# A change to a kernel

A Trainium2 kernel in raw Bass. Each change is traced through the code before it is run; then its result is given, and at the end why.

## The inputs

From the reference program:

~~~python
D_MODEL = 1024
BATCH = 1
SEQ = 1024
DEPTH = 2
DEC_BATCH = 8
DEC_SEQ = 1
PAST_LEN = 256
PAGE_SIZE = 128
MLSTM_HEADS = 4
MLSTM_DV = D_MODEL // 2 // MLSTM_HEADS
MLSTM_DK = MLSTM_DV // 2
MLSTM_CHUNK = 128
FOX_HEADS = 8
FOX_DH = D_MODEL // 2 // FOX_HEADS
Q_BLOCK = 128
RWKV_DH = 64
RWKV_HEADS = D_MODEL // RWKV_DH
RWKV_DECAY_RANK = 64
RWKV_A_RANK = 64
RWKV_G_RANK = 128
FFN_HIDDEN = -(-8 * D_MODEL // (3 * 256)) * 256
EPS = 1e-6
GN_EPS = 64e-5
IN_SIZES = (MLSTM_HEADS * MLSTM_DK, MLSTM_HEADS * MLSTM_DK, MLSTM_HEADS * MLSTM_DV, MLSTM_HEADS * MLSTM_DV,
            MLSTM_HEADS, MLSTM_HEADS, FOX_HEADS * FOX_DH, FOX_HEADS * FOX_DH, FOX_HEADS * FOX_DH, FOX_HEADS)
IN_COLS = sum(IN_SIZES)
MIX_WIDTH = MLSTM_HEADS * MLSTM_DV + FOX_HEADS * FOX_DH
kernel_name = 'mlstm_fox_rwkv7_hybrid_step'
~~~

The reference program's inputs, by name, type and shape:

~~~text
x_prompt: float32 [1, 1024, 1024]
x_sample: float32 [8, 1, 1024]
cache_fox_k: float32 [1, 20, 128, 8, 64]
cache_fox_v: float32 [1, 20, 128, 8, 64]
cache_fox_lf: float32 [1, 20, 128, 8]
state_mlstm_c: float32 [1, 8, 4, 64, 128]
state_mlstm_n: float32 [1, 8, 4, 64]
state_mlstm_m: float32 [1, 8, 4]
state_rwkv_s: float32 [1, 8, 16, 64, 64]
state_rwkv_shift: float32 [1, 8, 1024]
page_table: int32 [8, 2]
norm_g: float32 [2, 4, 1024]
hyb_w_in: float32 [1, 1024, 3088]
mlstm_i_bias: float32 [1, 4]
mlstm_f_bias: float32 [1, 4]
mlstm_out_g: float32 [1, 512]
fox_f_bias: float32 [1, 8]
hyb_w_out: float32 [1, 1024, 1024]
rwkv_mix: float32 [1, 6, 1024]
rwkv_w_r: float32 [1, 1024, 1024]
rwkv_w_k: float32 [1, 1024, 1024]
rwkv_w_v: float32 [1, 1024, 1024]
rwkv_w_o: float32 [1, 1024, 1024]
rwkv_w0: float32 [1, 1024]
rwkv_w1: float32 [1, 1024, 64]
rwkv_w2: float32 [1, 64, 1024]
rwkv_a0: float32 [1, 1024]
rwkv_a1: float32 [1, 1024, 64]
rwkv_a2: float32 [1, 64, 1024]
rwkv_g1: float32 [1, 1024, 128]
rwkv_g2: float32 [1, 128, 1024]
rwkv_k_k: float32 [1, 1024]
rwkv_k_a: float32 [1, 1024]
rwkv_r_k: float32 [1, 16, 64]
rwkv_ln_w: float32 [1, 1024]
rwkv_ln_b: float32 [1, 1024]
ffn_w_gate: float32 [2, 1024, 2816]
ffn_w_up: float32 [2, 1024, 2816]
ffn_w_down: float32 [2, 2816, 1024]
~~~

## The kernel

This version passes the check below. Parts that the changes do not touch are left out, as marked.

~~~python
import math
from contextlib import ExitStack
import numpy as np
import concourse.bass as bass
from concourse import mybir
F32 = mybir.dt.float32
F32R = mybir.dt.float32r
I32 = mybir.dt.int32
ALU = mybir.AluOpType
ACT = mybir.ActivationFunctionType
AX = mybir.AxisListType
P = 128
D = 1024
TP = 1024
NS = 8
T = TP + NS
KT = D // P
NCH = 3
CH = T // NCH
# ... lines 20 to 23 left out
HT = HID // P
# ... lines 25 to 32 left out
START = 1
LN2 = math.log(2.0)
class Steps:
    def __init__(self, sem, names):
        self.sem, self.names = sem, list(names)
# ... lines 38 to 41 left out
    def chain(self, eng, ins, name, n=None):
        ins.then_inc(self.sem, 1)
        eng.wait_ge(self.sem, (self[name] if n is None else self.of(name, n)) + START)
class Order:
    def __init__(self, sem, names, ahead, first, end, items):
        self.sem, self.value, self.done = sem, {}, 0
        for k in range(first, end):
            for name, stage in (x.split(":") for x in names.split()):
                if 0 <= k + ahead[stage] < items:
                    self.value[name, k + ahead[stage]] = len(self.value) + 1
    def of(self, name, n):
        return self.value[name, n] + START
    def turn(self, name, n):
        self.done += 1
        assert self.value[name, n] == self.done, (name, n)
        return 1
def decoder_step(nc, io):
    with ExitStack() as ctx:
        cursor = [(nc.sbuf_base + 31) // 32 * 32]
        def take(n_bytes):
            a = cursor[0]
            cursor[0] += (n_bytes + 31) // 32 * 32
            assert cursor[0] <= nc.sbuf_usable_end, ("SBUF is full", cursor[0])
            return a
        def sb(name, shape, dt=F32):
            return nc.alloc_sbuf_tensor_at(name, shape, dt, offset=take(4 * int(np.prod(shape[1:]))))
        sems = []
        def sem(name):
            sems.append(ctx.enter_context(nc.semaphore(name)))
            return sems[-1]
        def start(eng, part):
            for s in sems[part::5]:
                eng.sem_inc(s, START)
        def dram(name, shape):
# ... lines 76 to 82 stand in the diff
        slots["w_lo"] = take(2 * KT * P * 4)
        w_hi, w_lo = (nc.alloc_sbuf_tensor_at(n, [P, 2, KT, P], F32R, offset=slots[n]) for n in ("w_hi", "w_lo"))
        vecs = sb("vecs", [P, 172])
        cst = sb("cst", [P, 4])
        EPS_C, ONE_C, SHIFT_C, GN_C = (cst[:, i:i + 1] for i in range(4))
        SIZE = {"hl": 2 * KT * T * 4, "o": KT * T * 4, "h": KT * T * 4, "s": 5 * T * 4}
        base = {r: take(n) for r, n in SIZE.items()}
        small = [take(544), 544]
        def at(region, name, shape, offset, dt=F32):
            n = 4 * int(np.prod(shape[1:]))
            assert offset % 32 == 0 and offset + n <= SIZE[region], (name, offset, n, SIZE[region])
            return nc.alloc_sbuf_tensor_at(name, shape, dt, offset=base[region] + offset)
        def tiny(name, shape, dt=F32):
# ... lines 96 to 99 left out
            return nc.alloc_sbuf_tensor_at(name, shape, dt, offset=small[0] - n)
        VEC, column = {}, 0
        for name, n in (("norm_g", 64), ("rwkv_mix", 48), ("rwkv_w0", 8), ("rwkv_a0", 8), ("rwkv_k_k", 8),
# ... lines 103 to 106 left out
        def vec(name, k):
            return vecs[:, VEC[name] + k:VEC[name] + k + 1]
        ROW = T * 4
        act_hi = at("hl", "act_hi", [P, KT, T], 0, F32R)
        act_lo = at("hl", "act_lo", [P, KT, T], KT * ROW, F32R)
        oT = at("o", "oT", [P, KT, T], 0)
# ... lines 113 to 115 left out
        hf = at("s", "hf", [P, 2, T], 0)
# ... lines 117 to 120 left out
        stage = at("s", "stage", [P, 2, T], 3 * ROW)
        PS = ctx.enter_context(nc.psum_tensor("PS", [P, 8, 512], F32))
        def chunks(ap):
            return ap.rearrange("p (c n) -> p c n", c=NCH)
        def banks(u):
            return PS[:, 3 * u:3 * u + 3, 0:CH]
        proj = dram("proj", [24 * P, T])
        w_loaded = [sem("w_loaded0"), sem("w_loaded1")]
        w_hi_done = sem("w_hi_done")
        w_turn = sem("w_turn")
        w_split = [sem("w_split0"), sem("w_split1")]
        psum_full = [sem("psum_full0"), sem("psum_full1")]
        psum_free = [sem("psum_free0"), sem("psum_free1")]
        act_ready = sem("act_ready")
        hf_ready, hi_ready = sem("hf_ready"), sem("hi_ready")
        sq_ready, sq_used, ss_ready, ln_ready, rstd_ready = (
            sem(s) for s in ("sq_ready", "sq_used", "ss_ready", "ln_ready", "rstd_ready"))
        x_ready = sem("x_ready")
        o_ready = sem("o_ready")
        stored = [sem("stored0"), sem("stored1")]
# ... lines 141 to 146 left out
        plan = {}
        def step(name, n0, n1):
            plan[name] = tuple(used)
            used[0] += n0
            used[1] += n1
        step("gates", 1, 0)
# ... lines 153 to 160 stand in the diff
        step("ffn1", 8 * HGROUPS + HREST + 4, 8 * HGROUPS + HREST + 4)
        step("end", 0, 0)
        w_in = io["hyb_w_in"][0].rearrange("(k p) n -> p k n", p=P)
        w_out = io["hyb_w_out"][0].rearrange("(k p) n -> p k n", p=P)
        C_MI, C_MF, C_FQ, C_FF = 1536, 1540, 1544, 3080
        def setup_gpsimd(pool):
            pool.memset(w_raw[:, :, :, :], 0.0).then_inc(setup_done, 1)
# ... lines 168 to 174 left out
        x_in = at("o", "x_in", [P, NT, D], 0)
        xs_in = at("s", "xs_in", [NS, D], 0)
        vec_in = at("s", "vec_in", [P, 2, P], ROW)
# ... lines 178 to 180 left out
        def load_x_sync(sp):
# ... lines 182 to 185 left out
            for name, shape in (("norm_g", "l i (k p) -> (l i k) p"), ("rwkv_mix", "o i (k p) -> (o i k) p"),
# ... lines 187 to 213 left out
        def load_x_scalar(act):
            for t in range(NT):
                act.wait_ge(xt_full[0], t + 1 + START)
                x_copy(nc.scalar.copy, 0, t).then_inc(xt_free[0], 1)
            act.wait_ge(xt_full[0], NT + 1 + START)
            nc.scalar.copy(xT[:, :, TP:T], PS[:, 0, 0:KT * NS].rearrange("p (k n) -> p k n", k=KT)).then_inc(xt_free[0], 1)
# ... lines 220 to 226 left out
        def sum_ready(eng, n):
            if n in SUMMED_ON_TENSOR:
                eng.wait_ge(sq_used, KT * (n + 1) + START)
            else:
                eng.wait_ge(ss_ready, sum(x not in SUMMED_ON_TENSOR for x in range(n + 1)) + START)
        def squares(n, k):
            return (acc, lnv)[k % 2][:, :] if n in SUMMED_ON_TENSOR else sq[:, k % 2, :]
        def square_scalar(act, n, k, src):
# ... lines 235 to 237 left out
            return nc.scalar.activation(squares(n, k) if len(src.shape) == 2 else chunks(squares(n, k)), src, ACT.Square).then_inc(sq_ready, 1)
        def rstd_scalar(act, n):
# ... lines 240 to 243 left out
            nc.scalar.activation(chunks(lnv[:, :]), banks(0), ACT.Ln, bias=EPS_C, scale=1.0 / D).then_inc(ln_ready, 1)
# ... lines 245 to 251 left out
        def sum_vector(dve, n, k):
# ... lines 253 to 256 left out
            else:
                dve.wait_ge(sq_used, g + START)
                nc.vector.tensor_tensor(acc[:, :], acc[:, :], sq[:, k % 2, :], ALU.add).then_inc(sq_used, 1)
# ... lines 260 to 262 left out
        def stats_tensor(pe, n):
            if n in SUMMED_ON_TENSOR:
                pe.wait_ge(ln_ready, n + START)
                for k in range(KT):
                    pe.wait_ge(sq_ready, KT * n + k + 1 + START)
                    for c in range(NCH):
                        mm = nc.tensor.matmul(PS[:, c, 0:CH], ones[:, :], squares(n, k)[:, CH * c:CH * c + CH], start=(k == 0), stop=(k == KT - 1))
# ... lines 270 to 272 left out
            for c in range(NCH):
                mm = nc.tensor.matmul(PS[:, c, 0:CH], ones[:, :], acc[:, CH * c:CH * c + CH], start=True, stop=True)
            mm.then_inc(ss_ready, 1)
        def made(r):
            return r - (r > 1) - (r > 9)
        def split_vector(dve, r, make):
            for k in range(KT + 1):
                if k < KT:
                    if k >= 2:
                        dve.wait_ge(act_ready, KT * r + k - 1 + START)
                    make(k).then_inc(hf_ready, 1)
                if k >= 1:
                    dve.wait_ge(hf_ready, KT * made(r) + k + START)
                    dve.wait_ge(hi_ready, KT * r + k + START)
                    nc.vector.tensor_tensor(act_lo[:, k - 1, :], hf[:, (k - 1) % 2, :],
                                            act_hi[:, k - 1, :].bitcast(F32), ALU.subtract).then_inc(act_ready, 1)
        def split_scalar(act, r):
            for k in range(KT):
                act.wait_ge(hf_ready, KT * made(r) + k + 1 + START)
                nc.scalar.copy(act_hi[:, k, :], hf[:, k % 2, :]).then_inc(hi_ready, 1)
        def normed(dve, n):
            dve.wait_ge(rstd_ready, n + 1 + START)
            dve.wait_ge(gain_in, 1 + START)
            return lambda k: nc.vector.scalar_tensor_tensor(hf[:, k % 2, :], xT[:, k, :], gains[:, n, k:k + 1],
                                                            rstd[:, :], ALU.mult, ALU.mult)
# ... lines 298 to 303 stand in the diff
                        dve.wait_ge(x_ready, KT * m + k - 1 + START)
                    nc.vector.scalar_tensor_tensor(hf[:, k % 2, :], oT[:, k, :], gains[:, n, k:k + 1], rstd[:, :],
                                                   ALU.mult, ALU.mult).then_inc(add_t, 1)
                if k >= 1:
                    dve.wait_ge(add_t, KT * m + k + START)
                    nc.vector.tensor_tensor(xT[:, k - 1, :], xT[:, k - 1, :], hf[:, (k - 1) % 2, :],
                                            ALU.add).then_inc(x_ready, 1)
        def load_w(sp, u, k, src, dst=None):
            sp.wait_ge(w_split[u], k + START)
            sp.dma_start(w_raw[:, u, 0:src.shape[1], :] if dst is None else dst, src).then_inc(w_loaded[u], 16)
        def split_w(pool, u, k, kts, hi_count):
            pool.wait_ge(w_loaded[u], 16 * (k + 1) + START)
            pool.wait_ge(psum_full[u], k + START)
            pool.sem_inc(w_turn, 1)
            nc.gpsimd.tensor_copy(w_hi[:, u, 0:kts, :], w_raw[:, u, 0:kts, :]).then_inc(w_hi_done, 1)
            pool.wait_ge(w_hi_done, hi_count + START)
            nc.gpsimd.tensor_tensor(w_lo[:, u, 0:kts, :], w_raw[:, u, 0:kts, :],
                                    w_hi[:, u, 0:kts, :].bitcast(F32), ALU.subtract).then_inc(w_split[u], 1)
        def split_pairs(pool, name, pairs, kts, k_off=0):
            k0, k1 = plan[name][0] + k_off, plan[name][1] + k_off
            with pool.Fori(0, pairs) as i:
                split_w(pool, 0, k0 + i, kts, k0 + k1 + 2 * i + 1)
                split_w(pool, 1, k1 + i, kts, k0 + k1 + 2 * i + 2)
        def tile_products(pe, u, k, hi, lo, kts, ready, ready_base):
            pe.wait_ge(w_split[u], k + 1 + START)
            pe.wait_ge(psum_free[u], k + START)
            for kt in range(kts):
                pe.wait_ge(ready, ready_base + kt + 1 + START)
                for part, (w, x) in enumerate(((w_hi, hi), (w_hi, lo), (w_lo, hi))):
                    for c in range(NCH):
                        mm = nc.tensor.matmul(PS[:, 3 * u + c, 0:CH], w[:, u, kt, :], x[:, kt, CH * c:CH * c + CH],
                                              start=(kt == 0 and part == 0), stop=(kt == kts - 1 and part == 2))
            mm.then_inc(psum_full[u], 1)
        def gemm_tensor(pe, name, pairs, r, k_off=0):
            k0, k1 = plan[name][0] + k_off, plan[name][1] + k_off
            with pe.Fori(0, pairs) as i:
                tile_products(pe, 0, k0 + i, act_hi, act_lo, KT, act_ready, KT * r)
                tile_products(pe, 1, k1 + i, act_hi, act_lo, KT, act_ready, KT * r)
        def load_pairs(sp, name, pairs, w, c0=0, k_off=0):
            k0, k1 = plan[name][0] + k_off, plan[name][1] + k_off
            with sp.Fori(0, pairs) as i:
                load_w(sp, 0, k0 + i, w[:, :, bass.ds(i * (2 * P) + c0, P)])
                load_w(sp, 1, k1 + i, w[:, :, bass.ds(i * (2 * P) + (c0 + P), P)])
        def store_scalar(act, name, pairs, dst, row0, s0, func=ACT.Copy, k_off=0):
            k0, k1 = plan[name][0] + k_off, plan[name][1] + k_off
            with act.Fori(0, pairs) as i:
                for u, k in ((0, k0), (1, k1)):
                    act.wait_ge(psum_full[u], k + i + 1 + START)
                    act.wait_ge(stored[u], (i + s0) * 16 + START)
                    nc.scalar.activation(chunks(stage[:, u, :]), banks(u), func).then_inc(psum_free[u], 1)
                    act.wait_ge(psum_free[u], k + i + 1 + START)
                    act.dma_start(dst[bass.ds(i * (2 * P) + (row0 + P * u), P), :], stage[:, u, :]).then_inc(stored[u], 16)
        def keep_scalar(act, name, n, r):
            act.wait_ge(act_ready, KT * (r + 1) + START)
            for j in range(KT):
                u = j % 2
                k = plan[name][u] + j // 2
                act.wait_ge(psum_full[u], k + 1 + START)
                square_scalar(act, n, j, banks(u))
                nc.scalar.copy(chunks(oT[:, j, :]), banks(u)).then_inc(psum_free[u], 1)
# ... lines 364 to 371 left out
        def ffn_sync(sp, l):
            name = f"ffn{l}"
            k0, k1 = plan[name]
# ... lines 375 to 383 left out
        def ffn_gpsimd(pool, l):
            k0, k1 = plan[f"ffn{l}"]
# ... lines 386 to 391 left out
        def ffn_tensor(pe, l, r):
            k0, k1 = plan[f"ffn{l}"]
# ... lines 394 to 401 left out
        def ffn_scalar(act, l, n):
            k0, k1 = plan[f"ffn{l}"]
            h0 = l * HT
            def body(g, count):
                with act.Fori(0, count) as i:
                    act.wait_ge(psum_full[0], g * 8 + (i + (k0 + 1)) + START)
                    act.wait_ge(hid_ready, g * HG + (i + h0) + START)
                    nc.scalar.activation(chunks(sg[:, :]), banks(0), ACT.Silu).then_inc(psum_free[0], 1)
                    act.wait_ge(psum_free[1], g * 8 + (i + (k1 + 1)) + START)
                    nc.scalar.copy(hid_hi[:, bass.ds(i, 1), :], hf[:, 0:1, :]).then_inc(hid_hi_ready, 1)
            ffn_groups(act, body)
            act.wait_ge(hid_ready, (l + 1) * HT + START)
            for j in range(KT):
                act.wait_ge(psum_free[j % 2], HGROUPS * 8 + (k0, k1)[j % 2] + HREST + j // 2 + 1 + START)
                square_scalar(act, n, j, oT[:, j, :])
            rstd_scalar(act, n)
        def ffn_vector(dve, l, m, norm):
            k0, k1 = plan[f"ffn{l}"]
            h0 = l * HT
            dve.wait_ge(act_ready, KT * (m + 1) + START)
            nc.vector.memset(oT[:, :, :], 0.0).then_inc(o_zero, 1)
            dve.wait_ge(o_zero, l + 1 + START)
            def body(g, n):
                with dve.Fori(0, n) as i:
                    dve.wait_ge(psum_free[0], g * 8 + (i + (k0 + 1)) + START)
                    dve.wait_ge(psum_full[1], g * 8 + (i + (k1 + 1)) + START)
                    nc.vector.tensor_tensor(chunks(hf[:, 0, :]), banks(1), chunks(sg[:, :]), ALU.mult).then_inc(psum_free[1], 1)
                    dve.wait_ge(hid_hi_ready, g * HG + (i + (h0 + 1)) + START)
                    nc.vector.tensor_tensor(hid_lo[:, bass.ds(i, 1), :], hf[:, 0:1, :],
                                            hid_hi[:, bass.ds(i, 1), :].bitcast(F32), ALU.subtract).then_inc(hid_ready, 1)
                if n == HREST:
                    return
                with dve.Fori(0, KT // 2) as i:
                    for u, k in ((0, k0), (1, k1)):
                        dve.wait_ge(psum_full[u], g * 8 + (i + (k + n + 1)) + START)
                        tile = oT[:, bass.ds(2 * i + u, 1), :].rearrange("p o (c n) -> p (o c) n", c=NCH)
                        nc.vector.tensor_tensor(tile, banks(u), tile, ALU.add).then_inc(psum_free[u], 1)
# ... lines 439 to 507 left out
        def gates_scalar(act):
            row = lambda ap: ap.rearrange("p (c n) -> p c n", c=NCH)
# ... lines 510 to 560 left out
        def gate_tile(t):
# ... lines 562 to 564 left out
            row = 512 * (i % 3) + P * (i // 3)
# ... lines 566 to 635 left out
        d_page = [nc.alloc_sbuf_tensor_at(f"d_page{i}", [P, FH * DH], F32, offset=slots["w_hi" if i < 4 else "w_lo"] + 2048 * (i % 4)) for i in range(8)]
# ... lines 637 to 785 left out
        def hybrid_sync(sp):
            def weights(t):
                u, k, c, row = gate_tile(t)
# ... lines 789 to 816 left out
        def hybrid_gpsimd(pool):
            by = lambda ap: ap.rearrange("p (c n) -> p c n", c=NT)
            for t in range(2):
                u, k, _, _ = gate_tile(t)
                split_w(pool, u, k, KT, t + 2)
            for g in range(SLOTS):
                if g % KT == 0 and 1 <= g // KT and g // KT + 1 < GT:
                    u, k, _, _ = gate_tile(g // KT + 1)
# ... lines 825 to 841 left out
        def hybrid_tensor(pe):
# ... lines 843 to 882 left out
            for t in range(GT):
                u, k, _, _ = gate_tile(t)
# ... lines 885 to 910 left out
        def hybrid_scalar(act):
            for g in range(SLOTS):
# ... lines 913 to 949 left out
                if g % KT == KT - 1:
                    u, k, _, row = gate_tile(t)
# ... lines 952 to 1006 left out
        FSTEPS = FP * NT
# ... lines 1008 to 1028 left out
        def fox_tensor_names(j):
            b, p = j % NT, j // NT
            names = [f"Q{j + 1}"] if j + 1 < FSTEPS else []
            chunks = turn_chunks(j) if j < FSTEPS else []
# ... lines 1033 to 1039 left out
        def fox_scalar_names(j):
            b, p = j % NT, j // NT
            chunks = turn_chunks(j) if j < FSTEPS else []
# ... lines 1043 to 1050 left out
        def fox_vector_names(j):
            chunks = turn_chunks(j) if j < FSTEPS else []
# ... lines 1053 to 1163 left out
        def fox_tensor(pe):
# ... lines 1165 to 1265 left out
            for j in range(FSTEPS + 1):
# ... lines 1267 to 1269 left out
                chunks = turn_chunks(j) if j < FSTEPS else []
# ... lines 1271 to 1286 left out
        def fox_scalar(act):
            def keep_kv(p, n, h):
                name = f"{n}{p}.{h}"
                dst = (fx_vt if n == "v" else fx_kt)[p % 2]
# ... lines 1291 to 1314 left out
            def sample(j):
# ... lines 1316 to 1320 left out
                if j == 24:
                    act.wait_ge(FV.sem, FV["dneg"] + START)
                    nc.scalar.activation(d_pr[:, :], d_st[:, :], ACT.Exp, bias=d_max[:, :], accum_out=d_sumw[:, :]).then_inc(FA.sem, 1)
                if j == 26:
                    act.wait_ge(FT.sem, FT["DP"] + START)
                    nc.scalar.copy(d_pt[:, :, :].rearrange("p n b -> p (n b)"), PS[:, ring_bank("DP"), 0:2 * BF]).then_inc(FA.sem, 1)
                if j in (28, 31):
# ... lines 1328 to 1330 left out
                    for e in range(2):
                        nc.scalar.copy(d_of[64 * e:64 * e + 64, :, 4 * h:4 * h + 4], out[64 * e:64 * e + 64, :, 4 * h:4 * h + 4, e]).then_inc(FA.sem, 1)
# ... lines 1333 to 1336 left out
            for j in range(FSTEPS + 1):
                p, b = j // NT, j % NT
                chunks = turn_chunks(j) if j < FSTEPS else []
# ... lines 1340 to 1346 left out
                if j and j % 4 == 0:
# ... lines 1348 to 1351 left out
                    nc.scalar.copy(fx_rb[:, :], PS[:, ring_bank(f"R{i}"), :]).then_inc(FA.sem, 1)
# ... lines 1353 to 1356 left out
        def fox_vector(dve):
            reduce = nc.vector.tensor_tensor_reduce
            def least(j, e):
# ... lines 1360 to 1368 left out
                first = 3.0e38
                if b:
                    reduce(out[:, 0:w], both[:, 0:w], fx_F[x][:, e, 0:w], 1.0, 3.0e38, ALU.add, ALU.min, fx_part[:, j, e:e + 1]).then_inc(FV.sem, 1)
                    dve.wait_ge(FV.sem, FV[f"part{j}.{e}"] + START)
                    first = fx_part[:, j, e:e + 1]
                reduce(out[:, w:w + P], both[:, w:w + P], fx_Fd[x][:, e, b, :], 1.0, first, ALU.add, ALU.min, fx_min[:, j, e:e + 1]).then_inc(FV.sem, 1)
# ... lines 1375 to 1434 left out
        def mix_sync(sp, n, src, pieces):
            for i in pieces:
                sp.dma_start(oT[:, 2 * i:2 * i + 2, :], src.rearrange("(k p) t -> p k t", p=P)[:, 2 * i:2 * i + 2, :]).then_inc(mix_in[i], 16)
        def mix_split_scalar(act, r, n):
            for k in range(KT):
                act.wait_ge(mix_in[k // 2], 16 * n + 16 + START)
                nc.scalar.copy(act_hi[:, k, :], oT[:, k, :]).then_inc(hi_ready, 1)
        def mix_split_vector(dve, r, n):
            for k in range(KT):
                dve.wait_ge(mix_in[k // 2], 16 * n + 16 + START)
                dve.wait_ge(hi_ready, KT * r + k + 1 + START)
                nc.vector.tensor_tensor(act_lo[:, k, :], oT[:, k, :], act_hi[:, k, :].bitcast(F32), ALU.subtract).then_inc(act_ready, 1)
        def out_weights(sp, name, w, pairs):
            k0, k1 = plan[name]
            for i in pairs:
                for u, k in ((0, k0 + i), (1, k1 + i)):
                    load_w(sp, u, k, w[:, :, P * (2 * i + u):P * (2 * i + u) + P])
        xx = at("h", "xx", [P, KT, T], 0)
        sh_in = at("hl", "sh_in", [NS, D], 0)
        sh_out = at("s", "sh_out", [NS + 1, D], 2 * ROW)
        lora = at("s", "lora", [P, T], 2 * ROW)
        rw = dram("rw", [6 * D, T])
        RW = {n: i * D for i, n in enumerate("rkvsag")}
# ... lines 1458 to 1474 stand in the diff
            for k in range(KT):
                mm = nc.tensor.transpose(PS[:, 6, NS * k:NS * k + NS], sh_in[:, P * k:P * k + P], ident[0:NS, 0:NS])
            mm.then_inc(sh_turned, 1)
            pe.wait_ge(xx_ready, 3 + START)
            for k in range(KT):
                mm = nc.tensor.transpose(PS[0:NS + 1, 6 + k // 4, P * (k % 4):P * (k % 4) + P], oT[:, k, TP - 1:T], ident[:, :])
            mm.then_inc(sh_full, 1)
        def shift_vector(dve):
            dve.wait_ge(rstd_ready, 5 + START)
            for k in range(KT):
# ... lines 1485 to 1491 stand in the diff
            nc.vector.tensor_tensor(xx[:, :, TP:T], PS[:, 6, 0:KT * NS].rearrange("p (k n) -> p k n", k=KT),
                                    oT[:, :, TP:T], ALU.subtract).then_inc(xx_ready, 1)
            dve.wait_ge(xx_ready, 3 + START)
        def shift_scalar(act):
            act.wait_ge(sh_full, 1 + START)
            act.wait_ge(sq_used, KT * 5 + START)
            nc.scalar.copy(sh_out[:, :].rearrange("p (b n) -> p b n", b=2), PS[0:NS + 1, 6:8, :]).then_inc(sh_kept, 1)
            act.wait_ge(sh_kept, 1 + START)
# ... lines 1500 to 1586 stand in the diff
        GH = 2 * GP
        ITEMS = NT * NG
        W4 = GP * P
        LEVELS = (2, 4, 8, 16)
        half = lambda e: slice(DH * e, DH * e + DH)
        arenas = {"regions": [base["hl"], base["s"] + SIZE["s"]], "weights": [slots["w_hi"], slots["w_lo"] + 2 * KT * P * 4]}
        def room(name, shape, arena="regions"):
            offset, end = arenas[arena]
            arenas[arena][0] += (4 * int(np.prod(shape[1:])) + 31) // 32 * 32
            assert arenas[arena][0] <= end, (name, arenas[arena][0] - end)
            return nc.alloc_sbuf_tensor_at(name, shape, F32, offset=offset)
# ... lines 1598 to 1620 left out
        d_bd = {m: nc.alloc_sbuf_tensor_at(f"d_bd{m}", [P, P], F32, offset=slots["w_raw"] + 512 * i) for i, m in enumerate((2, 4, 8, 16))}
        d_lev = {m: nc.alloc_sbuf_tensor_at(f"d_lev{m}", [P, P], F32, offset=slots["w_raw"] + 4096 + 512 * i) for i, m in enumerate((1, 2, 4, 8, 16))}
        d_bd[1], d_bd[32], d_bd[64] = ident, m_bd32, m_bd64
        rsam = dram("rsam", [4, D, NS])
        SC = {n: sem(f"sc_{n}") for n in "region s_out z_in z_out s_turned s_copied".split()}
# ... lines 1626 to 1628 left out
        BA = Order(sem("sc_act"), "t:s sq:s pe0:s iP:s D:n t4:i ln:s rs:s ysq:o t8:i yln:o yrs:o t16:i tV:s nc:s n:s t32:i tB:s w21:i x21:i t64:i y:n f:s tK:s t2:s rkc:s", AHEAD, -2, ITEMS + 1, ITEMS)
# ... lines 1630 to 1634 left out
        ZV = Steps(sem("z_dve"), "k1 kp ss kkn b rk bv".split())
# ... lines 1636 to 1638 left out
        quad = lambda i: slice(32 * i, 32 * i + 32)
# ... lines 1640 to 1649 left out
        def scan_sync(sp):
            sp.wait_ge(SC["region"], 1 + START)
            tile = lambda ap: ap.rearrange("(q p) t -> p q t", p=P)
            for k in range(-4, ITEMS + 1):
                n, o = k + 4, k - 1
                if n < ITEMS:
                    c, g = item(n)
                    part = lambda name: tile(rw[RW[name] + W4 * g:RW[name] + W4 * g + W4, P * c:P * c + P])
                    if n >= 2:
                        sp.wait_ge(BG.sem, BG.of("e", n - 2))
                        sp.wait_ge(BA.sem, BA.of("f", n - 2))
                    for name in "skar":
                        sp.dma_start(f_in[name][:, n % 2, :, :], part(name)).then_inc(in_a[n % 2], 16)
                    for name in "vg":
                        sp.dma_start(f_in[name][:, n % 2, :, :], part(name)).then_inc(in_b[n % 2], 16)
# ... lines 1665 to 1670 stand in the diff
                        sp.dma_start(tile(rsam[i]), src[:, :, :]).then_inc(SC["z_out"], 16)
                if o >= 0:
                    c, g = item(o)
                    sp.wait_ge(BG.sem, BG.of("o", o))
                    sp.dma_start(tile(mix2[W4 * g:W4 * g + W4, P * c:P * c + P]), q_o[:, o % 2, :, :]).then_inc(out_st[o % 2], 16)
# ... lines 1676 to 1679 left out
            sp.wait_ge(SC["s_out"], 16 * NG + START)
            for x in range(2):
                sp.wait_ge(out_st[x], 16 * (ITEMS // 2) + START)
            sp.wait_ge(SC["z_out"], 64 + START)
        def scan_gpsimd(pool):
# ... lines 1685 to 1691 stand in the diff
                GM.chain(pool, pool.affine_select(out=view, in_=ones[:, :].rearrange("p (q i) -> p q i", i=m), compare_op=ALU.is_ge, fill=0.0,
                                                  base=0, pattern=[[-m, P // m], [0, m]], channel_multiplier=1), f"bd{m}a")
                GM.chain(pool, pool.affine_select(out=view, in_=view, compare_op=ALU.is_ge, fill=0.0,
                                                  base=m - 1, pattern=[[m, P // m], [0, m]], channel_multiplier=-1), f"bd{m}b")
            GM.chain(pool, pool.affine_select(out=m_strict[:, :], in_=ones[:, :], compare_op=ALU.is_ge, fill=0.0,
                                              base=-1, pattern=[[1, P]], channel_multiplier=-1), "strict")
            for m in (1, 2, 4, 8, 16):
                GM.chain(pool, tt(d_lev[m][:, :], d_bd[2 * m][:, :], d_bd[m][:, :], ALU.subtract), f"lev{m}")
# ... lines 1700 to 1706 left out
            for k in range(-2, ITEMS + 1):
# ... lines 1708 to 1738 left out
                if 0 <= o:
# ... lines 1740 to 1744 left out
                    tt(q_o[:, o % 2, :, :], q_o[:, o % 2, :, :], f_e[:, o % 4, :, :], ALU.add).then_inc(BG.sem, BG.turn("o", o))
# ... lines 1746 to 1753 left out
                if s < ITEMS:
# ... lines 1755 to 1758 left out
                    tt(bv, bv, per_pair("rwkv_ln_b", g), ALU.add).then_inc(BG.sem, BG.turn("ea", s))
# ... lines 1760 to 1798 left out
                        pe.wait_ge(BV.sem, BV.of("S", n - 1))
# ... lines 1800 to 1954 left out
            pe.wait_ge(BV.sem, BV.of("S", ITEMS - 1))
# ... lines 1956 to 1992 left out
                    AC(c_D[:, n % 2, :], c_dm[:, :], ACT.Exp, scale=-C0).then_inc(BA.sem, BA.turn("D", n))
# ... lines 1994 to 2095 left out
                        dve.wait_ge(BA.sem, BA.of("D", n - 1))
# ... lines 2097 to 2146 left out
                    dve.wait_ge(BA.sem, BA.of("D", n))
                    tt(new, new, column(c_D[:, n % 2, :]).broadcast_to([P, GP, DH]), ALU.mult).then_inc(BV.sem, BV.turn("S", n))
# ... lines 2149 to 2214 left out
                    pe.wait_ge(QA.sem, QA["k0"] + START)
# ... lines 2216 to 2220 left out
            pe.wait_ge(QA.sem, QA["k1"] + START)
# ... lines 2222 to 2298 left out
        def _(sp):
# ... lines 2300 to 2321 left out
        def _(pool):
# ... lines 2323 to 2335 left out
        def _(pe):
# ... lines 2337 to 2359 left out
        def _(act):
# ... lines 2361 to 2384 left out
        def _(dve):
# ... lines 2386 to 2427 left out
    arrays, io = {}, {}
# ... lines 2429 to 2431 left out
        io[name] = nc.dram_tensor(f"in_{name}_dram", a.shape, _mybir.dt.from_np(a.dtype), kind="ExternalInput").ap()
    for i, (name, shape) in enumerate(_OUTS):
        io[name] = nc.dram_tensor(f"out_{i}_dram", shape, _mybir.dt.float32, kind="ExternalOutput").ap()
# ... lines 2435 to 2437 left out
~~~

## The check

Each version is built for the chip and then run in the instruction-level simulator with its race detector on. The run must end, and the outputs must be finite and agree with the reference within bounds. A version can fail by a data race, a semaphore race, a deadlock, NaN or inf, wrong values, a read of memory that it has not written, or a refusal by the build. The simulator fills memory that was never written with NaN and refuses most reads of bytes that still belong to an earlier tile.

## Change 1, to the kernel above

~~~diff
--- before.py
+++ after.py
@@ -76,7 +76,8 @@
             return nc.dram_tensor(name, shape, F32, kind="Internal").ap()
         ident = sb("ident", [P, P])
         ones = sb("ones", [P, P])
-        xT = sb("xT", [P, KT, T])
+        base_xT = take(KT * T * 4)
+        xT = nc.alloc_sbuf_tensor_at("xT", [P, KT, T], F32, offset=base_xT)
         slots = {"w_raw": take(2 * KT * P * 4)}
         w_raw = nc.alloc_sbuf_tensor_at("w_raw", [P, 2, KT, P], F32, offset=slots["w_raw"])
         slots["w_hi"] = take(2 * KT * P * 4)
@@ -153,8 +154,8 @@
         step("in", 12, 12)
         step("out0", 4, 4)
         step("ffn0", 8 * HGROUPS + HREST + 4, 8 * HGROUPS + HREST + 4)
-        for m in "wag":
-            step(f"a_{m}", 1, 0)
+        step("a_wa", 1, 1)
+        step("a_g", 1, 1)
         for m in "rkv":
             step(f"a_{m}", 4, 4)
         step("out1", 4, 4)
@@ -298,6 +299,8 @@
         add_t = sem("add_t")
         def add_normed_vector(dve, n, m):
             dve.wait_ge(rstd_ready, n + 1 + START)
+            if n == 5:
+                dve.wait_ge(x_back, 16 + START)
             for k in range(KT + 1):
                 if k < KT:
                     if k >= 2:
@@ -1458,17 +1461,33 @@
         mix2 = dram("mix2", [D, T])
         sh_loaded, sh_turned, h_ready, xx_ready, sh_full, sh_kept, sh_stored = (
             sem(s) for s in ("sh_loaded", "sh_turned", "h_ready", "xx_ready", "sh_full", "sh_kept", "sh_stored"))
-        w2_loaded, lora_ready = sem("w2_loaded"), sem("lora_ready")
-        z_full, z_free = [sem("z_full0"), sem("z_full1")], [sem("z_free0"), sem("z_free1")]
-        w2_in = at("s", "w2_in", [P, D], 0)
+        lora_full, lora_hi_ready, lora_ready = sem("lora_full"), sem("lora_hi_ready"), sem("lora_ready")
+        z_full, z_free, act_used, x_back = sem("z_full"), sem("z_free"), sem("act_used"), sem("x_back")
+        w1_loaded, w2_loaded, lora_free = sem("w1_loaded"), sem("w2_loaded"), sem("lora_free")
+        x_kept = [sem("x_kept0"), sem("x_kept1")]
+        lora_hi, lora_lo = (nc.alloc_sbuf_tensor_at(n, [P, T], F32R, offset=base_xT + i * ROW) for i, n in enumerate(("lora_hi", "lora_lo")))
+        NZ = 6
+        z_st = [nc.alloc_sbuf_tensor_at(f"z_st{i}", [P, T], F32, offset=base_xT + (2 + i) * ROW) for i in range(NZ)]
+        z_out = [sem(f"z_out{i}") for i in range(NZ)]
+        xkeep = dram("xkeep", [P, KT * T])
         MIXES = (("w", 1), ("a", 4), ("g", 5), ("r", 0), ("k", 2), ("v", 3))
-        LORA = {"w": ("rwkv_w1", "rwkv_w2", 64, ACT.Tanh, "s"), "a": ("rwkv_a1", "rwkv_a2", 64, ACT.Copy, "a"),
-                "g": ("rwkv_g1", "rwkv_g2", 128, ACT.Sigmoid, "g")}
+        LORA = (("w", "wa", slice(0, 64), ACT.Tanh, "s"), ("a", "wa", slice(64, 128), ACT.Copy, "a"),
+                ("g", "g", slice(0, 128), ACT.Sigmoid, "g"))
         R0 = 3
         S0 = 12
         kt_of = lambda name: io[name][0].rearrange("(k p) n -> p k n", p=P)
+        by_tile = lambda name: io[name][0].rearrange("r (j n) -> r j n", n=P)
+        def act_free(eng, n, k):
+            name = (LORA[n][1] if n < 3 else MIXES[n][0])
+            if n == 0 and k == KT - 1:
+                eng.wait_ge(lora_full, 1 + START)
+            elif k == KT - 1:
+                u, count = (0, 1) if n < 3 else (1, 4)
+                eng.wait_ge(psum_full[u], plan[f"a_{name}"][u] + count + START)
+            else:
+                eng.wait_ge(act_used, (KT - 1) * n + k + 1 + START)
         def shift_sync(sp):
-            sp.wait_ge(psum_full[1], plan["a_w"][1] + START)
+            sp.wait_ge(psum_full[1], plan["a_wa"][1] + START)
             sp.dma_start(sh_in[:, :], io["state_rwkv_shift"][0]).then_inc(sh_loaded, 16)
         def shift_tensor(pe):
             pe.wait_ge(sh_loaded, 16 + START)
@@ -1485,7 +1504,7 @@
                 mm = nc.vector.scalar_tensor_tensor(oT[:, k, :], xT[:, k, :], gains[:, 4, k:k + 1], rstd[:, :], ALU.mult, ALU.mult)
                 mm.then_inc(h_ready, 1)
             dve.wait_ge(h_ready, KT + START)
-            dve.wait_ge(psum_free[1], plan["a_w"][1] + START)
+            dve.wait_ge(psum_free[1], plan["a_wa"][1] + START)
             nc.vector.tensor_tensor(xx[:, :, 1:TP], oT[:, :, 0:TP - 1], oT[:, :, 1:TP], ALU.subtract).then_inc(xx_ready, 1)
             nc.vector.tensor_scalar(xx[:, :, 0:1], oT[:, :, 0:1], -1.0, None, ALU.mult).then_inc(xx_ready, 1)
             dve.wait_ge(sh_turned, 1 + START)
@@ -1500,87 +1519,192 @@
             act.dma_start(io["p_rwkv_shift"][0], sh_out[0:1, :]).then_inc(sh_stored, 16)
             act.dma_start(io["s_rwkv_shift"][0], sh_out[1:NS + 1, :]).then_inc(sh_stored, 16)
         def mixes_sync(sp):
-            nl = 0
-            for n, (m, _) in enumerate(MIXES):
-                if m in LORA:
-                    w1, w2, rank = LORA[m][:3]
-                    load_w(sp, 0, plan[f"a_{m}"][0], kt_of(w1), w_raw[:, 0, :, 0:rank])
-                    sp.wait_ge(act_ready, KT * (R0 + n + 1) + START)
-                    sp.dma_start(w2_in[0:rank, :], io[w2][0]).then_inc(w2_loaded, 16)
+            k0, k1 = plan["a_wa"]
+            w1 = w_raw[:, 0, :, :]
+            sp.wait_ge(w_split[0], k0 + START)
+            sp.dma_start(w1[:, :, 0:64], kt_of("rwkv_w1")).then_inc(w1_loaded, 16)
+            sp.dma_start(w1[:, :, 64:128], kt_of("rwkv_a1")).then_inc(w_loaded[0], 16)
+            sp.wait_ge(w_split[1], k1 + START)
+            sp.dma_start(w_raw[0:64, 1, :, :], by_tile("rwkv_w2")).then_inc(w2_loaded, 16)
+            sp.dma_start(w_raw[64:128, 1, :, :], by_tile("rwkv_a2")).then_inc(w_loaded[1], 16)
+            sp.wait_ge(x_ready, 2 * KT + START)
+            for i, rows in enumerate((slice(0, 2), slice(2, KT))):
+                sp.dma_start(xkeep[:, rows.start * T:rows.stop * T], xT[:, rows, :].rearrange("p k t -> p (k t)")).then_inc(x_kept[i], 16)
+            k0, k1 = plan["a_g"]
+            load_w(sp, 0, k0, kt_of("rwkv_g1"))
+            load_w(sp, 1, k1, by_tile("rwkv_g2"))
+            for m in "rkv":
+                load_pairs(sp, f"a_{m}", 4, kt_of("rwkv_w_" + m))
+        def mixes_gpsimd(pool):
+            k0, k1 = plan["a_wa"]
+            pool.wait_ge(w1_loaded, 16 + START)
+            split_w(pool, 0, k0, KT, k0 + k1 + 1)
+            pool.wait_ge(w2_loaded, 16 + START)
+            split_w(pool, 1, k1, KT, k0 + k1 + 2)
+            k0, k1 = plan["a_g"]
+            split_w(pool, 0, k0, KT, k0 + k1 + 1)
+            split_w(pool, 0, k0 + 1, KT, k0 + k1 + 2)
+            split_w(pool, 1, k1, KT, k0 + k1 + 3)
+            split_w(pool, 1, k1 + 1, KT, k0 + k1 + 4)
+            k0, k1 = plan["a_r"]
+            with pool.Fori(1, 4) as i:
+                split_w(pool, 0, k0 + i, KT, k0 + k1 + 2 * i + 1)
+                split_w(pool, 1, k1 + i, KT, k0 + k1 + 2 * i + 2)
+            for m in "kv":
+                split_pairs(pool, f"a_{m}", 4, KT)
+        def mixes_tensor(pe):
+            def tile(n, u, k, full, also=lambda kt: None):
+                pe.wait_ge(w_split[u], k + 1 + START)
+                pe.wait_ge(psum_free[u], k + START)
+                for kt in range(KT):
+                    pe.wait_ge(act_ready, KT * (R0 + n) + kt + 1 + START)
+                    for part, (w, x) in enumerate(((w_hi, act_hi), (w_hi, act_lo), (w_lo, act_hi))):
+                        for c in range(NCH):
+                            mm = nc.tensor.matmul(PS[:, 3 * u + c, 0:CH], w[:, u, kt, :], x[:, kt, CH * c:CH * c + CH],
+                                                  start=(kt == 0 and part == 0), stop=(kt == KT - 1 and part == 2))
+                    mm.then_inc(full if kt == KT - 1 else act_used, 1)
+                    also(kt)
+            def second(n, j):
+                rows = LORA[n][2]
+                if j == 0:
+                    pe.wait_ge(lora_ready, n + 1 + START)
+                    pe.wait_ge(w_split[1], plan[f"a_{LORA[n][1]}"][1] + 1 + START)
+                    pe.wait_ge(psum_free[1], plan[f"a_{LORA[n][1]}"][1] + START)
+                if KT * n + j:
+                    pe.wait_ge(z_free, KT * n + j + START)
+                for part, (w, x) in enumerate(((w_hi, lora_hi), (w_hi, lora_lo), (w_lo, lora_hi))):
+                    for c in range(NCH):
+                        mm = nc.tensor.matmul(PS[:, 3 + c, 0:CH], w[rows, 1, j, :], x[rows, CH * c:CH * c + CH],
+                                              start=(part == 0), stop=(part == 2))
+                mm.then_inc(z_full, 1)
+            def between(n):
+                def also(kt):
+                    if kt >= 1:
+                        second(n, kt - 1)
+                    if kt == KT - 1:
+                        second(n, kt)
+                return also
+            tile(0, 0, plan["a_wa"][0], lora_full)
+            pe.wait_ge(lora_free, 1 + START)
+            tile(1, 0, plan["a_wa"][0], psum_full[0], between(0))
+            tile(2, 0, plan["a_g"][0], psum_full[0], between(1))
+            for n in (3, 4, 5):
+                k0, k1 = plan[f"a_{MIXES[n][0]}"]
+                if n == 3:
+                    tile(n, 0, k0, psum_full[0], between(2))
+                    tile_products(pe, 1, k1, act_hi, act_lo, KT, act_ready, KT * (R0 + n))
+                with pe.Fori(1 if n == 3 else 0, 3) as i:
+                    tile_products(pe, 0, k0 + i, act_hi, act_lo, KT, act_ready, KT * (R0 + n))
+                    tile_products(pe, 1, k1 + i, act_hi, act_lo, KT, act_ready, KT * (R0 + n))
+                tile_products(pe, 0, k0 + 3, act_hi, act_lo, KT, act_ready, KT * (R0 + n))
+                if n < 5:
+                    tile(n, 1, k1 + 3, psum_full[1])
                 else:
-                    load_pairs(sp, f"a_{m}", 4, kt_of("rwkv_w_" + m))
-        def mixes_gpsimd(pool):
-            for m, _ in MIXES:
-                k0, k1 = plan[f"a_{m}"]
-                if m in LORA:
-                    split_w(pool, 0, k0, KT, k0 + k1 + 1)
-                else:
-                    split_pairs(pool, f"a_{m}", 4, KT)
-        def mixes_tensor(pe):
-            for n, (m, _) in enumerate(MIXES):
-                r = R0 + n
-                if m not in LORA:
-                    gemm_tensor(pe, f"a_{m}", 4, r)
-                    continue
-                rank = LORA[m][2]
-                tile_products(pe, 0, plan[f"a_{m}"][0], act_hi, act_lo, KT, act_ready, KT * r)
-                pe.wait_ge(lora_ready, n + 1 + START)
-                pe.wait_ge(w2_loaded, 16 * n + 16 + START)
-                for j in range(KT):
-                    u = j % 2
-                    if 4 * n + j // 2:
-                        pe.wait_ge(z_free[u], 4 * n + j // 2 + START)
-                    for c in range(NCH):
-                        mm = nc.tensor.matmul(PS[:, 3 * u + c, 0:CH], w2_in[0:rank, P * j:P * j + P], lora[0:rank, CH * c:CH * c + CH],
-                                              start=True, stop=True)
-                    mm.then_inc(z_full[u], 1)
-                for u in range(2):
-                    pe.wait_ge(z_free[u], 4 * n + 4 + START)
+                    tile_products(pe, 1, k1 + 3, act_hi, act_lo, KT, act_ready, KT * (R0 + n))
         def mixes_scalar(act):
-            stores = S0
-            for n, (m, _) in enumerate(MIXES):
-                r = R0 + n
-                if n:
-                    for u in range(2):
-                        act.wait_ge(psum_full[u], plan[f"a_{m}"][u] + START)
-                split_scalar(act, r)
-                if m not in LORA:
-                    store_scalar(act, f"a_{m}", 4, rw, RW[m], stores)
-                    stores += 4
-                    continue
-                _, _, rank, func, out = LORA[m]
-                k0 = plan[f"a_{m}"][0]
-                act.wait_ge(psum_full[0], k0 + 1 + START)
+            def hi(n, ks):
+                for k in ks:
+                    act.wait_ge(hf_ready, KT * (made(R0) + n) + k + 1 + START)
+                    if n:
+                        act_free(act, n - 1, k)
+                    nc.scalar.copy(act_hi[:, k, :], hf[:, k % 2, :]).then_inc(hi_ready, 1)
+            def first(n):
+                m, pair, rows, func, _ = LORA[n]
+                k0 = plan[f"a_{pair}"][0]
                 if n == 0:
+                    act.wait_ge(lora_full, 1 + START)
                     act.wait_ge(sh_stored, 32 + START)
                 else:
-                    act.wait_ge(z_full[1], 4 * n + START)
-                nc.scalar.activation(chunks(lora[:, :])[0:rank], PS[0:rank, 0:3, 0:CH], func).then_inc(psum_free[0], 1)
-                act.wait_ge(psum_free[0], k0 + 1 + START)
-                act.sem_inc(lora_ready, 1)
-                for j in range(KT):
-                    u = j % 2
-                    act.wait_ge(z_full[u], 4 * n + j // 2 + 1 + START)
-                    act.wait_ge(stored[u], 16 * (stores + j // 2) + START)
-                    dst = chunks(stage[:, u, :])
-                    if m == "g":
-                        ins = nc.scalar.copy(dst, banks(u))
-                    else:
-                        ins = nc.scalar.activation(dst, banks(u), ACT.Sigmoid, bias=vec(f"rwkv_{m}0", j))
-                    ins.then_inc(z_free[u], 1)
-                    act.wait_ge(z_free[u], 4 * n + j // 2 + 1 + START)
-                    act.dma_start(rw[RW[out] + P * j:RW[out] + P * j + P, :], stage[:, u, :]).then_inc(stored[u], 16)
-                stores += 4
+                    act.wait_ge(psum_full[0], k0 + 1 + START)
+                if n == 2:
+                    act.wait_ge(lora_ready, 2 + START)
+                done, count = (lora_free, 1) if n == 0 else (psum_free[0], k0 + 1)
+                nc.scalar.activation(chunks(lora[:, :])[rows], PS[rows, 0:3, 0:CH], func).then_inc(done, 1)
+                act.wait_ge(done, count + START)
+            def rounded(n):
+                rows = LORA[n][2]
+                if n == 0:
+                    act.wait_ge(x_kept[0], 16 + START)
+                    act.wait_ge(h_ready, KT + START)
+                if n == 2:
+                    act.wait_ge(z_full, 2 * KT + START)
+                nc.scalar.copy(lora_hi[rows, :], lora[rows, :]).then_inc(lora_hi_ready, 1)
+            def keep(n, j):
+                m, _, _, _, out = LORA[n]
+                q = KT * n + j
+                act.wait_ge(z_full, q + 1 + START)
+                if q == 0:
+                    act.wait_ge(x_kept[1], 16 + START)
+                if q >= NZ:
+                    act.wait_ge(z_out[q % NZ], 16 * (q // NZ) + START)
+                dst = chunks(z_st[q % NZ][:, :])
+                if m == "g":
+                    ins = nc.scalar.copy(dst, banks(1))
+                else:
+                    ins = nc.scalar.activation(dst, banks(1), ACT.Sigmoid, bias=vec(f"rwkv_{m}0", j))
+                ins.then_inc(z_free, 1)
+                act.wait_ge(z_free, q + 1 + START)
+                act.dma_start(rw[RW[out] + P * j:RW[out] + P * j + P, :], z_st[q % NZ][:, :]).then_inc(z_out[q % NZ], 16)
+                if n >= 1 and j == KT - 1:
+                    act.sem_inc(psum_full[1], 1)
+                    act.sem_inc(psum_free[1], 1)
+            def store(n, u, i, k, row):
+                act.wait_ge(psum_full[u], k + i + 1 + START)
+                act.wait_ge(stored[u], (i + (S0 + 4 * (n - 3))) * 16 + START)
+                nc.scalar.copy(chunks(stage[:, u, :]), banks(u)).then_inc(psum_free[u], 1)
+                act.wait_ge(psum_free[u], k + i + 1 + START)
+                act.dma_start(row, stage[:, u, :]).then_inc(stored[u], 16)
+            hi(0, range(KT))
+            for n in range(3):
+                hi(n + 1, [0])
+                first(n)
+                if n:
+                    keep(n - 1, KT - 2)
+                hi(n + 1, [1])
+                rounded(n)
+                if n:
+                    keep(n - 1, KT - 1)
+                for k in range(2, KT):
+                    hi(n + 1, [k])
+                    keep(n, k - 2)
+            for n in (3, 4, 5):
+                m = MIXES[n][0]
+                k = plan[f"a_{m}"]
+                fixed = lambda i, u: rw[RW[m] + P * (2 * i + u):RW[m] + P * (2 * i + u) + P, :]
+                if n == 3:
+                    store(n, 0, 0, k[0], fixed(0, 0))
+                    keep(2, KT - 2)
+                    keep(2, KT - 1)
+                    store(n, 1, 0, k[1], fixed(0, 1))
+                with act.Fori(1 if n == 3 else 0, 3) as i:
+                    for u in range(2):
+                        store(n, u, i, k[u], rw[bass.ds(i * (2 * P) + (RW[m] + P * u), P), :])
+                store(n, 0, 3, k[0], fixed(3, 0))
+                if n < 5:
+                    hi(n + 1, range(4))
+                store(n, 1, 3, k[1], fixed(3, 1))
+                if n < 5:
+                    hi(n + 1, range(4, KT))
         def mixes_vector(dve):
-            for n, (m, i) in enumerate(MIXES):
-                if n:
-                    for u in range(2):
-                        dve.wait_ge(psum_full[u], plan[f"a_{m}"][u] + START)
-                    if n <= 3:
-                        dve.wait_ge(z_full[0], 4 * n + START)
-                        dve.wait_ge(z_full[1], 4 * n + START)
-                split_vector(dve, R0 + n, lambda k: nc.vector.scalar_tensor_tensor(
-                    hf[:, k % 2, :], xx[:, k, :], vec("rwkv_mix", KT * i + k), oT[:, k, :], ALU.mult, ALU.add))
+            h0, a0 = KT * made(R0), KT * R0
+            for g in range(KT * len(MIXES) + 1):
+                if g < KT * len(MIXES):
+                    k, i = g % KT, MIXES[g // KT][1]
+                    if g >= 2:
+                        dve.wait_ge(act_ready, a0 + g - 1 + START)
+                    nc.vector.scalar_tensor_tensor(hf[:, k % 2, :], xx[:, k, :], vec("rwkv_mix", KT * i + k), oT[:, k, :],
+                                                   ALU.mult, ALU.add).then_inc(hf_ready, 1)
+                if g >= 1:
+                    n, k = divmod(g - 1, KT)
+                    dve.wait_ge(hf_ready, h0 + g + START)
+                    dve.wait_ge(hi_ready, a0 + g + START)
+                    if n:
+                        act_free(dve, n - 1, k)
+                    nc.vector.tensor_tensor(act_lo[:, k, :], hf[:, k % 2, :], act_hi[:, k, :].bitcast(F32), ALU.subtract).then_inc(act_ready, 1)
+                    if 1 <= n <= 3 and k == 1:
+                        rows = LORA[n - 1][2]
+                        dve.wait_ge(lora_hi_ready, n + START)
+                        nc.vector.tensor_tensor(lora_lo[rows, :], lora[rows, :], lora_hi[rows, :].bitcast(F32), ALU.subtract).then_inc(lora_ready, 1)
         C0 = math.exp(-0.5)
         NG = 2
         GP = RH // 2 // NG
@@ -1665,6 +1789,8 @@
                 if n == 0:
                     for name in "rkav":
                         sp.dma_start(z_in[name][:, :, :], tile(rw[RW[name]:RW[name] + D, TP:T])).then_inc(SC["z_in"], 16)
+                if k == 2:
+                    sp.dma_start(xT[:, :, :].rearrange("p k t -> p (k t)"), xkeep[:, :]).then_inc(x_back, 16)
                 if k == 4:
                     sp.wait_ge(ZV.sem, ZV["bv"] + START)
                     for i, src in enumerate((z_kp, z_kk, z_b, z_bv)):
@@ -1685,7 +1811,9 @@
             tt = nc.gpsimd.tensor_tensor
             for u in range(2):
                 pool.wait_ge(psum_free[u], plan["out1"][u] + START)
-                pool.wait_ge(stored[u], 16 * 36 + START)
+                pool.wait_ge(stored[u], 16 * 24 + START)
+            for i in range(NZ):
+                pool.wait_ge(z_out[i], 16 * 24 // NZ + START)
             pool.sem_inc(SC["region"], 1)
             for m in (2, 4, 8, 16, 32, 64):
                 view = d_bd[m][:, :].rearrange("p (q i) -> p q i", i=m)
~~~

### Trace

1. The hunks in order.
 - `xT` gets an explicit offset, `base_xT`, with the same size.
 - The plan replaces `a_w, a_a, a_g` (1,0 each) by `a_wa` and `a_g` (1,1 each).
 - `add_normed_vector` with n == 5 waits on `x_back`.
 - New semaphores arrive, and `lora_hi`, `lora_lo` and six `z_st` tiles are laid over the rows of `xT`. A DRAM tensor `xkeep` and the helper `act_free` are added.
 - `shift_sync` and `shift_vector` use the new plan name.
 - All five `mixes_*` functions are rewritten; they touch `act_hi`, `act_lo`, `hf`, `w_hi`, `w_lo`, PSUM banks 0-5 and `act_used`.
 - `scan_sync` reloads `xT` at k == 2.
 - `scan_gpsimd` waits for `stored` at 16*24 and for each `z_out` at 16*4.

2. Overlay on `xT`. `lora_hi` is row 0, `lora_lo` is row 1, and `z_st` holds rows 2 to 7, so eight rows fill KT = 8 exactly. `rounded(0)` waits `x_kept[0]` (rows 0-1 saved) and `h_ready` at KT (the Vector reads of `xT` are done). `keep(0, 0)` waits `x_kept[1]` before the first `z_st` write. DVE writes `lora_lo` only after `lora_hi_ready`, which follows those waits. Could the saved copy be stale? The save waits `x_ready` at `2 * KT`, the end of the second residual add.

3. Restore. The reload in `scan_sync` follows `SC["region"]`, which the pool raises after every `z_out` reaches 64 and after `psum_free` reaches the `out1` base. 24 stores over 6 slots give 4 each, or 64. `stored`: S0 = 12, plus 4 each for r, k and v, is 24. The reader with n == 5 waits `x_back` at 16, a full DMA count. That closes.

4. Weight slots. Write a = `plan["a_wa"]`. The pool splits (0, a0) and (1, a1) with `w_hi_done` targets a0+a1+1 and +2. For `a_g` the base is a0+a1+2, with targets +1 to +4; r starts from base+2, and at i = 1 its target is base+5. Contiguous. The overwrite of `w_hi[0]` with g1 needs `psum_full[0]` at a0+1, which is tile 1 ended, after both w and a used the slot. `w_hi[1]` for g2 needs `psum_full[1]` at a1+1, raised by ACT after `keep(1, 7)`.

5. Can the second products and ACT deadlock? Tile n+1 issues `second(n, kt-1)` after kt. At kt = 7 it raises `full` first, then issues `second(n, 6)` and `second(n, 7)`. ACT runs `keep(n, 0..5)` alongside hi 2..7, then `first(n+1)`, which needs only `full`, then `keep(n, 6)` and `keep(n, 7)`. For n = 2, `store(3, 0, 0)` needs `psum_full[0]`, raised before `second(2, 6)`, which itself needs only `z_free` 22 from `keep(2, 5)`. No cycle there.

6. PSUM. `first(0)` reads banks 0-2 and raises `lora_free`; PE waits for it before tile 1. `first(1)` and `first(2)` raise `psum_free[0]` to a0+1 and a0+2, matching the waits of tiles 2 and 3. Banks 3-5 alternate through `z_full` and `z_free`, so each copy ends before the next product.

7. The lora rows. `first(2)` rewrites all of `lora` after `lora_ready` 2, when DVE has read both halves. `rounded(2)` rewrites `lora_hi` after `z_full` 16, when PE has finished both earlier second products; DVE's `lora_lo` write follows through `lora_hi_ready` 3. Ordered.

8. `act_used`, counted by hand. `tile` ends every kt with `mm.then_inc(full if kt == KT - 1 else act_used, 1)`, so every call adds 7. Calls: tile(0) gives 1..7, tile(1) gives 8..14, tile(2) gives 15..21. Then, for n == 3, `tile(n, 0, k0, psum_full[0], between(2))` gives 22..28. The last r tile, `tile(n, 1, k1 + 3, psum_full[1])`, gives 29..35.

9. What does the overwrite of r's activations wait for? `act_free(eng, 3, k)` with k < 7 waits `(KT - 1) * n + k + 1` = 22 + k, which is 22..28. Those values come from r's first tile of eight, not its last. So `act_used` does not hold `hi(4, ...)` back until the last reader.

10. Does ACT's own program order close this? The sequence is `store(n, 0, 3, ...)`, then `hi(n + 1, range(4))`, then `store(n, 1, 3, ...)`. The first store waits `psum_full[0]` at k0+4, the end of the seventh r tile. The eighth, `tile(3, 1, k1+3)`, is issued after it and reads `act_hi` and `act_lo` rows 0 to 7. Nothing before `hi(4, 0..3)` waits for those reads. `hf_ready` for mix k comes from DVE, which depends on earlier `act_ready` values and not on that tile.

11. So `nc.scalar.copy(act_hi[:, k, :], hf[:, k % 2, :])` for k = 0..3 is unordered with the eighth tile's matmul reads of `act_hi` row k. DVE's `act_lo` write has the same hole: `act_free(dve, 3, k)` is met early, and `hi_ready` adds only ACT's order. The Trainium skill's overview page says engines run in parallel and synchronize only through semaphores, so nothing else orders them. Rows 4..7 are covered by `store(3, 1, 3)`, which waits `psum_full[1]` at k1+4.

12. The next mix repeats it: `act_free(eng, 4, k)` waits 29..35, reached by the eighth r tile, while the last k-mix tile would give 36..42. Earlier mixes (n = 0, 1, 2) have exact counts: 1..7, 8..14, 15..21, each from the right tile.

13. Weighing. The one fault found is met at the change from mix r to mix k: ACT and DVE may overwrite rows 0..3 of `act_hi` and `act_lo` while PE still has its last r tile to read. The missing order holds on every schedule, so the race detector should report it before any output is compared; wrong r, or later wrong k, would only follow. No earlier fault appeared in the printed lines. The forecast is a data race.

Verdict before the run: it fails with a data race (chance of passing: 5 in 100).

### Result

The version failed with a data race.

~~~text
RaceCondition: Single-core race (core 0)
WRITE(act_hi_57) without proper synchronization with prior op READ(act_hi_57) which is PE instruction #9367, but this WRITE is only synchronized with PE instructions through #9360.
Prior Instruction I-8753 :  PE Matmult out=[dt.float32@PS_set+1536:[[4096, 128], [1, 344]]] in=[dt.float32r@act_hi_57_set:[[8256, 128], [1, 344]], dt.float32r@w_lo_54_set+1024:[[2048, 128], [1, 128]]] start_tensor_calc=False stop_tensor_calc=False tile_size=(128, 128) tile_position=(0, 0) 
Current Instruction I-19294 : ACT TensorCopy wait:S[act_used]>=23 out=[dt.float32r@act_hi_57_set:[[8256, 128], [1, 1032]]] in=[dt.float32@hf_63_set:[[2064, 128], [1, 1032]]]  update:S[hi_ready]++1
~~~

## Trying a fix

Steps 8 to 12 found this: `act_used>=23` is 22 plus `START`, mix k's row 0. The Matmult I-8753 reads `act_hi` row 0 with output at +1536, bank 3, and `w_lo` +1024, slot 1: the eighth r tile. `act_free` must skip seven extra counts from n = 3.

~~~diff
--- before.py
+++ after.py
@@ -1486,5 +1486,5 @@
                 eng.wait_ge(psum_full[u], plan[f"a_{name}"][u] + count + START)
             else:
-                eng.wait_ge(act_used, (KT - 1) * n + k + 1 + START)
+                eng.wait_ge(act_used, (KT - 1) * (n + (n >= 3)) + k + 1 + START)
         def shift_sync(sp):
             sp.wait_ge(psum_full[1], plan["a_wa"][1] + START)
~~~

For n = 3 the waits become 29 to 35, the last r tile; for n = 4 they become 36 to 42, the last k tile. ACT and DVE both use the helper. No cycle arises: the eighth tile needs `psum_free[1]` only from the store at i = 2, which ACT issues before `hi(4, range(4))`. The remaining risk is a later fault hidden by this one, in the restore of `xT` or in left-out lines. Chance of passing: 85 in 100.

The patched version passed the check.

The pass confirms that the two mixes' thresholds, applied together, close the fault without a deadlock, and no hidden fault showed; the patched version was not run on a chip. It cures the fault: rows 0 to 6 wait for their own reads in the last tile of mixes r and k, and the overlap stays. No run tested mix k's half alone. Row 7 already waited for `psum_full[1]`, so no other place needs mending.

## Why change 1 failed

The rule: before a buffer is overwritten, its writer must be ordered after the buffer's last read, here by a count that cannot be reached until that read has ended. It is the race message's rule, and the Trainium skill's overview states that engines run in parallel and synchronize only through semaphores, so a chip could read overwritten activations too. Before the change, ACT and DVE both waited for `psum_full` of both halves before each new mix.

The trace in hindsight. Steps 8 to 11 decided it, and the forecast of a data race held.

Step 5 is false where it says `first(n+1)`, "which needs only `full`": `first(2)` also has `act.wait_ge(lora_ready, 2 + START)`, and `hi(n + 2, [0])` and `hi(n + 2, [1])` stand on either side of `first(n + 1)`, the second of them before `keep(n, 7)`. Neither makes a cycle, since the passing run ended.

The twin fault of step 12 and step 11's `act_lo` hole go through the same line, so the patched version has neither. Its pass also supports the closures of steps 2 to 7 in the simulator.

To carry over. When a wait counts completions as a fixed number per item, count the increments of every call that raises that semaphore; an item that makes two calls shifts the threshold for itself and all later items.
